# A change to a kernel

A Trainium2 kernel in Tile. Each change is traced through the code before it is run; then its result is given, and at the end why.

## The inputs

From the reference program:

~~~python
D_MODEL = 1024
BATCH = 1
SEQ = 4096
DEPTH = 1
DEC_BATCH = 8
DEC_SEQ = 8
PAST_LEN = 4096
PAGE_SIZE = 128
HEAD_DIM = 64
ATTN_HEADS = D_MODEL // 128
KV_HEADS = max(1, ATTN_HEADS // 4)
Q_PER_KV = ATTN_HEADS // KV_HEADS
ATTN_DIM = ATTN_HEADS * HEAD_DIM
KV_DIM = KV_HEADS * HEAD_DIM
WINDOW = 128
ATTN_BLOCK = WINDOW
MEM_HEADS = 4
MEM_DIM = MEM_HEADS * HEAD_DIM
N_MEM = 256
CONV_DIM = D_MODEL - ATTN_DIM - MEM_DIM
CONV_W = 3
CONV_BUF = CONV_W - 1
MIX_DIM = CONV_DIM + ATTN_DIM + MEM_DIM
IN_DIM = 4 * CONV_DIM + 2 * ATTN_DIM + 2 * KV_DIM + 2 * MEM_DIM
RMS_EPS = 1e-6
kernel_name = "hymba_conv_swa_sink_memxattn_step"
_drawn_inputs = setup_inputs
def setup_inputs(seed: int = 0) -> dict:
    key = jax.random.key(seed)
    ks = jax.random.split(key, 20)
    f32 = jnp.float32
    nrm = lambda k, shp, sc: jax.random.normal(k, shp, f32) * sc
    return {
        "x_prompt": nrm(ks[0], (BATCH, SEQ, D_MODEL), 1.0),
        "x_sample": nrm(ks[1], (DEC_BATCH, DEC_SEQ, D_MODEL), 1.0),
        "mem_prompt": nrm(ks[2], (BATCH, N_MEM, D_MODEL), 1.0),
        "cache_win_k": nrm(ks[3], (DEPTH, DEC_BATCH, WINDOW, KV_HEADS, HEAD_DIM), 1.0),
        "cache_win_v": nrm(ks[4], (DEPTH, DEC_BATCH, WINDOW, KV_HEADS, HEAD_DIM), 1.0),
        "state_conv": nrm(ks[5], (DEPTH, DEC_BATCH, CONV_BUF, CONV_DIM), 1.0),
        "cache_mem_k": nrm(ks[6], (DEPTH, DEC_BATCH, N_MEM, MEM_HEADS, HEAD_DIM), 1.0),
        "cache_mem_v": nrm(ks[7], (DEPTH, DEC_BATCH, N_MEM, MEM_HEADS, HEAD_DIM), 1.0),
        "norm_pre": 1.0 + nrm(ks[8], (DEPTH, D_MODEL), 0.05),
        "norm_post": 1.0 + nrm(ks[9], (DEPTH, D_MODEL), 0.05),
        "norm_mem": 1.0 + nrm(ks[10], (DEPTH, D_MODEL), 0.05),
        "w_in": nrm(ks[11], (DEPTH, D_MODEL, IN_DIM), D_MODEL ** -0.5),
        "conv_w": nrm(ks[12], (DEPTH, CONV_W, CONV_DIM), CONV_W ** -0.5),
        "attn_sinks": nrm(ks[13], (DEPTH, ATTN_HEADS), 0.5),
        "w_mem_kv": nrm(ks[14], (DEPTH, D_MODEL, 2 * MEM_DIM), D_MODEL ** -0.5),
        "w_out": nrm(ks[15], (DEPTH, MIX_DIM, D_MODEL), MIX_DIM ** -0.5),
    }
def setup_inputs(seed=0):
    import zlib
    import numpy as np
    out = dict(_drawn_inputs(seed))
    spreads = {}
    factors = {'attn_sinks': 8.0}
    for name, (base, spread) in spreads.items():
        noise = np.random.default_rng([zlib.crc32(name.encode()), seed]).standard_normal(out[name].shape)
        drawn = base * np.exp(spread * noise) if base else spread * noise
        out[name] = jnp.asarray(drawn.astype(out[name].dtype))
    for name, factor in factors.items():
        out[name] = (out[name] * factor).astype(out[name].dtype)
    return out
~~~

## The kernel

This version passes the check below.

~~~python
from contextlib import ExitStack
import concourse.bass as bass
import concourse.tile as tile
from concourse import mybir
from concourse.masks import make_identity
from concourse._compat import with_exitstack
F32 = mybir.dt.float32
F32R = mybir.dt.float32r
U8 = mybir.dt.uint8
AF = mybir.ActivationFunctionType
ALU = mybir.AluOpType
AX = mybir.AxisListType
P = 128
D = 1024
KT = D // P
HD = 64
NS = 64
NB = 8
N0 = 256
NC = 384
NCH = 11
EPS = 1e-6
SCALE = 0.125
NEG = -3.0e38
def chunk_tokens(c):
    return N0 if c == 0 else NC
def chunk_start(c):
    return 0 if c == 0 else N0 + (c - 1) * NC
def f(ap):
    return ap.bitcast(F32)
@with_exitstack
def hybrid_layer(ctx: ExitStack, tc: tile.TileContext, a: dict):
    nc = tc.nc
    TE, V, S, G, DMA = nc.tensor, nc.vector, nc.scalar, nc.gpsimd, nc.sync
    const = ctx.enter_context(tc.tile_pool(name="const", bufs=1))
    wpool = ctx.enter_context(tc.tile_pool(name="wpool", bufs=12))
    rawpool = ctx.enter_context(tc.tile_pool(name="rawpool", bufs=2))
    tiny = ctx.enter_context(tc.tile_pool(name="tiny", bufs=4))
    ps = ctx.enter_context(tc.tile_pool(name="ps", bufs=1, space=bass.MemoryType.PSUM))
    proj = ctx.enter_context(ExitStack())
    hpool = proj.enter_context(tc.tile_pool(name="hpool", bufs=20))
    xpool = proj.enter_context(tc.tile_pool(name="xpool", bufs=2))
    def psum(tag, name):
        return ps.tile([P, 512], F32, tag=tag, name=name, bufs={"z": 2, "s": 3}.get(tag, 1))
    ident = const.tile([P, P], F32, name="ident")
    make_identity(nc, ident)
    ones = const.tile([P, 1], F32, name="ones")
    V.memset(ones, 1.0)
    mhalf = const.tile([P, 4], F32, name="mhalf")
    G.memset(mhalf, -0.5)
    gpre = const.tile([P, KT], F32, name="gpre")
    DMA.dma_start(gpre, a["gpre"])
    gmem = const.tile([P, KT], F32, name="gmem")
    DMA.dma_start(gmem, a["gmem"])
    convw = const.tile([P, 2, 3], F32, name="convw")
    DMA.dma_start(convw, a["convw"])
    sink = const.tile([P, 8], F32, name="sink")
    DMA.dma_start(sink, a["sinks"].partition_broadcast(P))
    nsink = const.tile([P, 8], F32, name="nsink")
    V.tensor_scalar(nsink, sink, -1.0, None, op0=ALU.mult)
    wmask = const.tile([P, 2, P], U8, name="wmask")
    with tc.tile_pool(name="mload", bufs=1) as ml:
        wmf = ml.tile([P, 2, P], F32, name="wmf")
        DMA.dma_start(wmf, a["wmask"])
        G.tensor_copy(wmask, wmf)
    rall = const.tile([P, 33], F32, name="rall")
    zs = const.tile([P, 14, NS], F32, name="zs")
    mix_s = const.tile([P, 8, NS], F32, name="mix_s")
    mixd = [tc.dram_tile([P, 8, chunk_tokens(c)], F32, name=f"mixd{c}") for c in range(NCH)]
    def split(hi, lo, src, hi_engine=S):
        if hi_engine is S:
            S.copy(hi, src)
        else:
            hi_engine.tensor_copy(hi, src)
        V.tensor_tensor(lo, src, f(hi), op=ALU.subtract)
    def load_weight(src, name):
        w = wpool.tile([P, 2, 1024], F32R, tag="w", name=name)
        for i in range(2):
            cs = slice(512 * i, 512 * i + 512)
            raw = rawpool.tile([P, 512], F32, tag="raw", name=f"{name}r{i}")
            DMA.dma_start(raw, src[:, cs])
            split(w[:, 0, cs], w[:, 1, cs], raw)
        return w
    def prep_load(c, ph):
        ns = NS if c == 0 else 0
        n = ns + chunk_tokens(c)
        xh = []
        for half in range(2):
            t = xpool.tile([P, 4, NC], F32, tag="x", name=f"x{ph}_{c}_{half}")
            src = a["xt0"] if c == 0 else a["xt"][c - 1]
            DMA.dma_start(t[:, :, :n], src[:, 4 * half : 4 * half + 4, :])
            xh.append(t)
        return [xh[k // 4][:, k % 4, :n] for k in range(KT)]
    def col_blocks(c):
        if c == 0:
            return [(32, 0, NS), (0, NS, P), (1, NS + P, P)]
        return [(2 + 3 * (c - 1) + i, i * P, P) for i in range(3)]
    class Prep:
        def __init__(self, c, ph, sqpool=None):
            self.c, self.ph, self.sqpool = c, ph, sqpool
            self.n = (NS if c == 0 else 0) + chunk_tokens(c)
            self.h = []
        def load(self):
            self.x = prep_load(self.c, self.ph)
        def squares(self, ks):
            c, n, x, sqpool = self.c, self.n, self.x, self.sqpool
            for k in ks:
                if k == 0:
                    self.acc = sqpool.tile([P, NC], F32, tag="acc", name=f"acc{c}")
                    S.activation(self.acc[:, :n], x[k], AF.Square)
                else:
                    sq = sqpool.tile([P, NC], F32, tag="sq", name=f"sq{c}_{k}")
                    S.activation(sq[:, :n], x[k], AF.Square)
                    G.tensor_tensor(self.acc[:, :n], self.acc[:, :n], sq[:, :n], op=ALU.add)
        def stats(self):
            c = self.c
            ss = psum("r", f"ss{c}")
            ms = tiny.tile([P, 4], F32, tag="ms", name=f"ms{c}")
            for i, (b, off, w) in enumerate(col_blocks(c)):
                TE.matmul(ss[:w, i : i + 1], self.acc[:, off : off + w], ones, start=True, stop=True)
                V.tensor_scalar(ms[:w, i : i + 1], ss[:w, i : i + 1], 1.0 / D, EPS, op0=ALU.mult, op1=ALU.add)
                G.tensor_tensor(rall[:w, b : b + 1], ms[:w, i : i + 1], mhalf[:w, 0:1], op=ALU.pow)
        def spread(self):
            self.rb = psum("r", f"rb{self.ph}_{self.c}")
            for b, off, w in col_blocks(self.c):
                TE.matmul(self.rb[:, off : off + w], rall[:w, b : b + 1].to_broadcast([w, P]), ident[:w, :w], start=True, stop=True)
        def scale(self, ks):
            for k in ks:
                V.scalar_tensor_tensor(self.x[k], self.x[k], gpre[:, k : k + 1], self.rb[:, : self.n], op0=ALU.mult, op1=ALU.mult)
        def split(self, ks):
            n = self.n
            for k in ks:
                hi = hpool.tile([P, NC], F32R, tag="h", name=f"hi{self.ph}_{self.c}_{k}")
                lo = hpool.tile([P, NC], F32R, tag="h", name=f"lo{self.ph}_{self.c}_{k}")
                split(hi[:, :n], lo[:, :n], self.x[k])
                self.h.append((hi[:, :n], lo[:, :n]))
        def all(self):
            self.load()
            if self.sqpool is not None:
                self.squares(range(KT))
                self.stats()
            self.spread()
            for k in range(KT):
                self.scale([k])
                self.split([k])
    class Pipe:
        def __init__(self):
            self.waiting, self.active = [], []
        def add(self, unit):
            self.waiting.append(unit)
        def tick(self):
            self.active = [u for u in self.active if next(u, None) is not None]
            if self.waiting:
                u = self.waiting.pop(0)
                if next(u, None) is not None:
                    self.active.append(u)
        def drain(self):
            while self.waiting or self.active:
                self.tick()
    def project(h, w, n, name, mid=None):
        z = psum("z", name)
        i = 0
        for k in range(KT):
            if k == KT // 2 and mid is not None:
                mid()
            whi = w[:, 0, k * P : (k + 1) * P]
            wlo = w[:, 1, k * P : (k + 1) * P]
            for l, r in ((whi, h[k][0]), (whi, h[k][1]), (wlo, h[k][0])):
                TE.matmul(z[:, :n], l, r, start=i == 0, stop=i == 3 * KT - 1)
                i += 1
        return z
    def silu_gate(dst, z, n):
        S.activation(dst, z[:, :n], AF.Tanh, scale=0.5)
        V.scalar_tensor_tensor(dst, dst, 1.0, z[:, :n], op0=ALU.add, op1=ALU.mult)
    def stack_q(q0, q1, z, n):
        S.copy(q0[0:64, :n], z[0:64, :n])
        S.copy(q1[64:128, :n], z[64:128, :n])
        V.tensor_tensor(q0[64:128, :n], z[0:64, :n], f(q0[0:64, :n]), op=ALU.subtract)
        V.tensor_tensor(q1[0:64, :n], z[64:128, :n], f(q1[64:128, :n]), op=ALU.subtract)
    wx = [load_weight(a["w_in"][i], f"wx{i}") for i in range(12)]
    with ExitStack() as px:
        kv = px.enter_context(tc.tile_pool(name="memkv", bufs=1))
        qp = px.enter_context(tc.tile_pool(name="xq", bufs=4))
        gp = px.enter_context(tc.tile_pool(name="xg", bufs=2))
        cp = px.enter_context(tc.tile_pool(name="conv", bufs=2))
        pp = px.enter_context(tc.tile_pool(name="xp", bufs=3))
        sqp = px.enter_context(tc.tile_pool(name="sq", bufs=1))
        mk = kv.tile([P, 2, 4, 256], F32R, name="mk")
        mv = kv.tile([P, 2, 2, 256], F32R, name="mv")
        def mem_kv():
            acc = [psum("s", f"mem_acc{m}") for m in range(2)]
            ss = [psum("pv", "mem_ss0"), psum("t", "mem_ss1")]
            for k in range(KT):
                xm = pp.tile([P, 256], F32, tag="p", name=f"xm{k}")
                DMA.dma_start(xm, a["memt"][:, k, :])
                wm = pp.tile([P, 512], F32, tag="pt", name=f"wm{k}", bufs=2)
                DMA.dma_start(wm, a["wmem"][:, k, :])
                sq = sqp.tile([P, NC], F32, tag="sq", name=f"msq{k}")
                S.activation(sq[:, :256], xm, AF.Square)
                for m in range(2):
                    TE.matmul(ss[m][:, 0:1], sq[:, m * P : (m + 1) * P], ones, start=k == 0, stop=k == KT - 1)
                V.tensor_scalar(xm, xm, gmem[:, k : k + 1], None, op0=ALU.mult)
                for m in range(2):
                    TE.matmul(acc[m], xm[:, m * P : (m + 1) * P], wm, start=k == 0, stop=k == KT - 1)
            for m in range(2):
                ms = tiny.tile([P, 4], F32, tag="ms", name=f"mms{m}")
                V.tensor_scalar(ms[:, 0:1], ss[m][:, 0:1], 1.0 / D, EPS, op0=ALU.mult, op1=ALU.add)
                rm = tiny.tile([P, 4], F32, tag="ms", name=f"mrm{m}")
                G.tensor_tensor(rm[:, 0:1], ms[:, 0:1], mhalf[:, 0:1], op=ALU.pow)
                o = pp.tile([P, 512], F32, tag="p", name=f"mkv{m}")
                V.tensor_scalar(o, acc[m], rm[:, 0:1], None, op0=ALU.mult)
                DMA.dma_start(a["o_memk"][m * P : (m + 1) * P, :], o[:, 0:256])
                DMA.dma_start(a["o_memv"][m * P : (m + 1) * P, :], o[:, 256:512])
                split(mv[:, 0, m, :], mv[:, 1, m, :], o[:, 256:512])
                t = psum("t", f"mkt{m}")
                for j in range(2):
                    TE.transpose(t[:, j * P : (j + 1) * P], o[:, j * P : (j + 1) * P], ident)
                for h in range(4):
                    j, r = h // 2, (h % 2) * 64
                    src = t[r : r + 64, j * P : (j + 1) * P]
                    for half in range(2):
                        S.copy(mk[half * 64 : half * 64 + 64, 0, h, m * P : (m + 1) * P], src)
                    for half in range(2):
                        V.tensor_tensor(mk[half * 64 : half * 64 + 64, 1, h, m * P : (m + 1) * P], src,
                                        f(mk[r : r + 64, 0, h, m * P : (m + 1) * P]), op=ALU.subtract)
        def xattn_unit(qs, g, b, off, j):
            s = psum("s", f"xs{b}_{j}")
            s3 = s.rearrange("p (h k) -> p h k", h=2)
            for hh in range(2):
                for part in range(2):
                    TE.matmul(s3[:, hh, :], qs[2 * j + hh][:, off : off + P], mk[:, part, 2 * j + hh, :],
                              start=part == 0, stop=part == 1)
            mx = tiny.tile([P, 4], F32, tag="mx", name=f"xmx{b}_{j}")
            V.tensor_reduce(mx[:, 0:2], s3, axis=AX.X, op=ALU.max)
            nm = tiny.tile([P, 4], F32, tag="nm", name=f"xnm{b}_{j}")
            V.tensor_scalar(nm[:, 0:2], mx[:, 0:2], -SCALE, None, op0=ALU.mult)
            den = tiny.tile([P, 4], F32, tag="den", name=f"xden{b}_{j}")
            p = pp.tile([P, 2, 256], F32, tag="p", name=f"xp{b}_{j}")
            for hh in range(2):
                S.activation(p[:, hh, :], s3[:, hh, :], AF.Exp, bias=nm[:, hh : hh + 1], scale=SCALE,
                             accum_out=den[:, hh : hh + 1])
            rd = tiny.tile([P, 4], F32, tag="rd", name=f"xrd{b}_{j}")
            V.reciprocal(rd[:, 0:2], den[:, 0:2])
            for hh in range(2):
                G.tensor_scalar(p[:, hh, :], p[:, hh, :], rd[:, hh : hh + 1], 1.0, op0=ALU.mult, op1=ALU.mult)
            yield 1
            t = psum("t", f"xt{b}_{j}")
            t4 = t.rearrange("p (kt h q) -> p kt h q", kt=2, h=2)
            for hh in range(2):
                for kt in range(2):
                    TE.transpose(t4[:, kt, hh, :], p[:, hh, kt * P : (kt + 1) * P], ident)
            pt = pp.tile([P, 2, 512], F32R, tag="pt", name=f"xpt{b}_{j}", bufs=2)
            split(pt[:, 0, :], pt[:, 1, :], t)
            yield 1
            o = psum("pv", f"xo{b}_{j}")
            i = 0
            for kt in range(2):
                for vp, q in ((0, 0), (0, 1), (1, 0)):
                    TE.matmul(o[:, 0:256], mv[:, vp, kt, j * P : (j + 1) * P], pt[:, q, kt * 256 : (kt + 1) * 256],
                              start=i == 0, stop=i == 5)
                    i += 1
            for hh in range(2):
                r = slice(hh * 64, hh * 64 + 64)
                V.scalar_tensor_tensor(g[r, j, off : off + P], o[r, hh * P : (hh + 1) * P], 0.5,
                                       g[r, j, off : off + P], op0=ALU.mult, op1=ALU.mult)
        ub_prev = [None, None]
        def conv_stage(c, ct, h, n, ns):
            np_ = n - ns
            z_c = project(h, wx[4 * ct], n, f"zcc{c}_{ct}")
            ub = cp.tile([P, 2 + NC], F32, tag=f"ub{ct}", name=f"ub{c}_{ct}")
            S.copy(ub[:, 2 : 2 + np_], z_c[:, ns:n])
            if ns:
                us = cp.tile([P, NB, 10], F32, tag="us", name=f"us{ct}")
                S.copy(us[:, :, 2:10], z_c[:, :ns].rearrange("p (b t) -> p b t", b=NB))
                DMA.dma_start(us[:, :, 0:2], a["convst"][ct])
                V.memset(ub[:, 0:2], 0.0)
            else:
                m = 2 + chunk_tokens(c - 1)
                V.tensor_copy(ub[:, 0:2], ub_prev[ct][:, m - 2 : m])
            ub_prev[ct] = ub
            yield
            z_h = project(h, wx[1 + 4 * ct], n, f"zch{c}_{ct}")
            V.tensor_tensor(ub[:, 2 : 2 + np_], z_h[:, ns:n], ub[:, 2 : 2 + np_], op=ALU.mult)
            acc = cp.tile([P, NC], F32, tag="cacc", name=f"cacc{c}_{ct}")
            parts = [(ub, acc[:, ns:n], np_, None)]
            if ns:
                V.tensor_tensor(us[:, :, 2:10], z_h[:, :ns].rearrange("p (b t) -> p b t", b=NB), us[:, :, 2:10], op=ALU.mult)
                parts.append((us, acc[:, :ns].rearrange("p (b t) -> p b t", b=NB), 8, 1))
                DMA.dma_start(a["o_convs"][ct], us[:, :, 8:10])
            if c == NCH - 1:
                DMA.dma_start(a["o_convp"][ct], ub[:, np_ : np_ + 2])
            for u, dst, m, batched in parts:
                for i in range(3):
                    src = u[:, :, i : i + m] if batched else u[:, i : i + m]
                    if i == 0:
                        V.tensor_scalar(dst, src, convw[:, ct, 0:1], None, op0=ALU.mult)
                    else:
                        V.scalar_tensor_tensor(dst, src, convw[:, ct, i : i + 1], dst, op0=ALU.mult, op1=ALU.add)
            yield
            th = cp.tile([P, NC], F32, tag="th", name=f"cth{c}_{ct}")
            silu_gate(th[:, :n], project(h, wx[2 + 4 * ct], n, f"zcg{c}_{ct}"), n)
            yield
            z_b = project(h, wx[3 + 4 * ct], n, f"zcb{c}_{ct}")
            V.scalar_tensor_tensor(th[:, :n], z_b[:, :n], 0.5, th[:, :n], op0=ALU.mult, op1=ALU.mult)
            G.tensor_tensor(acc[:, :n], acc[:, :n], th[:, :n], op=ALU.mult)
            DMA.dma_start(mixd[c][:, ct, :], acc[:, ns:n])
            if ns:
                V.tensor_copy(mix_s[:, ct, :], acc[:, :ns])
            yield
        pipe = Pipe()
        prep = Prep(0, "x", sqp)
        prep.all()
        done = None
        for c in range(NCH):
            ns = NS if c == 0 else 0
            n = ns + chunk_tokens(c)
            h = prep.h
            nxt = Prep(c + 1, "x", sqp) if c + 1 < NCH else None
            slot = 0
            for ct in range(2):
                for _ in conv_stage(c, ct, h, n, ns):
                    pipe.tick()
                    if nxt is not None:
                        if slot == 1:
                            nxt.load()
                        if 3 <= slot <= 6:
                            nxt.squares([2 * (slot - 3), 2 * (slot - 3) + 1])
                        if slot == 7:
                            nxt.stats()
                            nxt.spread()
                    slot += 1
            pipe.drain()
            if done is not None:
                done()
            g = gp.tile([P, 2, NC], F32, tag="g", name=f"xg{c}")
            for j in range(2):
                silu_gate(g[:, j, :n], project(h, wx[8 + j], n, f"zmg{c}_{j}"), n)
                if nxt is not None:
                    nxt.scale(range(4 * j, 4 * j + 4))
            if ns:
                V.tensor_copy(zs[:, 12:14, :], g[:, :, :ns])
            if c == 0:
                mem_kv()
            qs = []
            for j in range(2):
                if j == 1 and nxt is not None:
                    nxt.split(range(KT))
                z = project(h, wx[10 + j], n, f"zmq{c}_{j}")
                q0 = qp.tile([P, NC], F32R, tag="q", name=f"xq{c}_{j}0")
                q1 = qp.tile([P, NC], F32R, tag="q", name=f"xq{c}_{j}1")
                stack_q(q0, q1, z, n)
                qs += [q0, q1]
                if ns:
                    S.copy(zs[:, 10 + j, :], z[:, :ns])
            for b, off, w in col_blocks(c):
                if w == P:
                    for j in range(2):
                        pipe.add(xattn_unit(qs, g, b, off, j))
            def done(c=c, g=g, ns=ns, n=n):
                DMA.dma_start(mixd[c][:, 2:4, :], g[:, :, ns:n])
            prep = nxt
        pipe.drain()
        done()
    ww = [load_weight(a["w_in"][12 + i], f"ww{i}") for i in range(10)]
    with ExitStack() as pw:
        kp = pw.enter_context(tc.tile_pool(name="wk", bufs=1))
        qp = pw.enter_context(tc.tile_pool(name="wq", bufs=8))
        gp = pw.enter_context(tc.tile_pool(name="wg", bufs=2))
        vp_ = pw.enter_context(tc.tile_pool(name="wv", bufs=4))
        pp = pw.enter_context(tc.tile_pool(name="wp", bufs=2))
        kst = kp.tile([P, 4, P + NC], F32R, name="kst")
        negs = kp.tile([P, 2, P], F32, name="negs")
        G.memset(negs, NEG)
        V.memset(f(kst[:, :, 0:P]), 0.0)
        v_prev = [None]
        def window_unit(b, off, boff, kvh, qs, g, vt, vt_prev):
            first = b == 0
            sm = pp.tile([P, 4, P], F32, tag="sm", name=f"sm{b}_{kvh}")
            for half in range(2):
                s = psum("s", f"ws{b}_{kvh}_{half}")
                s3 = s.rearrange("p (h k) -> p h k", h=2)
                for hh in range(2):
                    for part in range(2):
                        TE.matmul(s3[:, hh, :], qs[2 * (2 * half + hh) + kvh][:, off : off + P],
                                  kst[:, 2 * kvh + part, boff : boff + 2 * P], start=part == 0, stop=part == 1)
                S.copy(sm[:, 2 * half : 2 * half + 2, :], s3[:, :, P : 2 * P])
                V.copy_predicated(sm[:, 2 * half : 2 * half + 2, :], wmask, negs if first else s3[:, :, 0:P])
            mx = tiny.tile([P, 4], F32, tag="mx", name=f"wmx{b}_{kvh}")
            V.tensor_reduce(mx, sm, axis=AX.X, op=ALU.max)
            nm = tiny.tile([P, 4], F32, tag="nm", name=f"wnm{b}_{kvh}")
            V.scalar_tensor_tensor(nm, mx, -SCALE, nsink[:, 4 * kvh : 4 * kvh + 4], op0=ALU.mult, op1=ALU.min)
            es = tiny.tile([P, 4], F32, tag="es", name=f"wes{b}_{kvh}")
            V.tensor_tensor(es, nm, sink[:, 4 * kvh : 4 * kvh + 4], op=ALU.add)
            S.activation(es, es, AF.Exp)
            den = tiny.tile([P, 4], F32, tag="den", name=f"wden{b}_{kvh}")
            for hh in range(4):
                S.activation(sm[:, hh, :], sm[:, hh, :], AF.Exp, bias=nm[:, hh : hh + 1], scale=SCALE,
                             accum_out=den[:, hh : hh + 1])
            V.tensor_tensor(den, den, es, op=ALU.add)
            rd = tiny.tile([P, 4], F32, tag="rd", name=f"wrd{b}_{kvh}")
            V.reciprocal(rd, den)
            for hh in range(4):
                G.tensor_scalar(sm[:, hh, :], sm[:, hh, :], rd[:, hh : hh + 1], 1.0, op0=ALU.mult, op1=ALU.mult)
            yield 1
            t = psum("t", f"wt{b}_{kvh}")
            for hh in range(4):
                TE.transpose(t[:, hh * P : (hh + 1) * P], sm[:, hh, :], ident)
            pt = pp.tile([P, 2, 4, P], F32R, tag="pt", name=f"wpt{b}_{kvh}")
            t3 = t.rearrange("p (h q) -> p h q", h=4)
            split(pt[:, 0], pt[:, 1], t3)
            steps = []
            if not first:
                pv = pp.tile([P, 2, 4, P], F32R, tag="pv", name=f"wpv{b}_{kvh}")
                for part in range(2):
                    G.affine_select(pv[:, part], f(pt[:, part]), pattern=[[0, 4], [-1, P]], compare_op=ALU.is_gt, fill=0.0,
                                    base=0, channel_multiplier=1)
                steps += [(vt_prev[:, x], pv[:, y]) for x, y in ((0, 0), (0, 1), (1, 0))]
            for part in range(2):
                G.affine_select(pt[:, part], f(pt[:, part]), pattern=[[0, 4], [1, P]], compare_op=ALU.is_ge, fill=0.0,
                                base=0, channel_multiplier=-1)
            steps += [(vt[:, x], pt[:, y]) for x, y in ((0, 0), (0, 1), (1, 0))]
            yield 1
            o = psum("pv", f"wo{b}_{kvh}")
            for i, (l, r) in enumerate(steps):
                TE.matmul(o, l, r.rearrange("p h q -> p (h q)"), start=i == 0, stop=i == len(steps) - 1)
            r = slice(kvh * 64, kvh * 64 + 64)
            V.scalar_tensor_tensor(g[r, :, off : off + P], o[r].rearrange("p (h q) -> p h q", h=4), 0.5,
                                   g[r, :, off : off + P], op0=ALU.mult, op1=ALU.mult)
        pipe = Pipe()
        prep = Prep(0, "w")
        prep.all()
        done = None
        for c in range(NCH):
            ns = NS if c == 0 else 0
            n = ns + chunk_tokens(c)
            last = c == NCH - 1
            h = prep.h
            nxt = Prep(c + 1, "w") if not last else None
            g = gp.tile([P, 4, NC], F32, tag="g", name=f"wg{c}")
            for j in range(4):
                z = project(h, ww[j], n, f"zag{c}_{j}", pipe.tick)
                pipe.tick()
                silu_gate(g[:, j, :n], z, n)
            pipe.drain()
            if done is not None:
                done()
            if ns:
                V.tensor_copy(zs[:, 6:10, :], g[:, :, :ns])
            if nxt is not None:
                nxt.load()
                nxt.spread()
            qs = []
            for j in range(4):
                z = project(h, ww[4 + j], n, f"zq{c}_{j}")
                q0 = qp.tile([P, NC], F32R, tag="q", name=f"wq{c}_{j}0")
                q1 = qp.tile([P, NC], F32R, tag="q", name=f"wq{c}_{j}1")
                stack_q(q0, q1, z, n)
                qs += [q0, q1]
                if ns:
                    S.copy(zs[:, j, :], z[:, :ns])
                if nxt is not None:
                    nxt.scale([2 * j, 2 * j + 1])
            z = project(h, ww[8], n, f"zk{c}")
            if c > 0:
                m = chunk_tokens(c - 1)
                V.tensor_copy(kst[:, :, 0:P], f(kst[:, :, m : m + P]))
            for kvh in range(2):
                src = z[kvh * 64 : kvh * 64 + 64, ns:n]
                m = n - ns
                for half in range(2):
                    S.copy(kst[half * 64 : half * 64 + 64, 2 * kvh, P : P + m], src)
                for half in range(2):
                    V.tensor_tensor(kst[half * 64 : half * 64 + 64, 2 * kvh + 1, P : P + m], src,
                                    f(kst[kvh * 64 : kvh * 64 + 64, 2 * kvh, P : P + m]), op=ALU.subtract)
            if ns:
                S.copy(zs[:, 4, :], z[:, :ns])
            if last:
                kl = pp.tile([P, P], F32, tag="kl", name="kl", bufs=1)
                S.copy(kl, z[:, n - P : n])
                DMA.dma_start(a["o_kp"], kl)
            if nxt is not None:
                nxt.split(range(KT))
            z = project(h, ww[9], n, f"zv{c}")
            vT = pp.tile([P, NC], F32, tag="sm", name=f"vT{c}")
            S.copy(vT[:, :n], z[:, :n])
            if ns:
                V.tensor_copy(zs[:, 5, :], vT[:, :ns])
            if last:
                DMA.dma_start(a["o_vp"], vT[:, n - P : n])
            vts = []
            for b, off, w in col_blocks(c):
                if w == P:
                    t = psum("t", f"vtp{b}")
                    TE.transpose(t[:, 0:P], vT[:, off : off + P], ident)
                    vt = vp_.tile([P, 2, P], F32R, tag="v", name=f"vt{b}")
                    split(vt[:, 0, :], vt[:, 1, :], t[:, 0:P])
                    vts.append(vt)
            i = 0
            for b, off, w in col_blocks(c):
                if w == P:
                    for kvh in range(2):
                        pipe.add(window_unit(b, off, off - ns, kvh, qs, g, vts[i], v_prev[0]))
                    v_prev[0] = vts[i]
                    i += 1
            def done(c=c, g=g, ns=ns, n=n):
                DMA.dma_start(mixd[c][:, 4:8, :], g[:, :, ns:n])
            prep = nxt
        pipe.drain()
        done()
    proj.close()
    wo = [load_weight(a["w_out"][k], f"wo{k}") for k in range(KT)]
    with ExitStack() as py:
        yp = py.enter_context(tc.tile_pool(name="yp", bufs=2))
        sp = py.enter_context(tc.tile_pool(name="sp", bufs=1))
        gpost = sp.tile([P, D], F32, name="gpost")
        DMA.dma_start(gpost, a["gpost"].partition_broadcast(P))
        def y_block(b, i):
            if b == 32:
                m, raw = NS, mix_s
                xsrc, dst = a["x_s"], a["o_ys"]
            else:
                m = P
                c = 0 if b < 2 else 1 + (b - 2) // 3
                off = b * P - chunk_start(c)
                raw = yp.tile([P, 8, P], F32, tag="mix", name=f"mix{b}")
                DMA.dma_start(raw, mixd[c][:, :, off : off + P])
                xsrc, dst = a["x_p"][b * P : (b + 1) * P, :], a["o_yp"][b * P : (b + 1) * P, :]
            xr = yp.tile([P, D], F32, tag="xr", name=f"xr{b}")
            DMA.dma_start(xr[:m], xsrc)
            hi = yp.tile([P, 8, P], F32R, tag="mhi", name=f"mhi{b}")
            lo = yp.tile([P, 8, P], F32R, tag="mlo", name=f"mlo{b}")
            split(hi[:, :, :m], lo[:, :, :m], raw)
            st = tiny.tile([P, 4], F32, tag="ms", name=f"yst{b}")
            y = []
            yn = yp.tile([P, D], F32, tag="yn", name=f"yn{b}")
            for half in range(2):
                acc = psum("z" if i % 2 == 0 else "s", f"y{b}_{half}")
                cs = slice(half * 512, half * 512 + 512)
                j = 0
                for k in range(KT):
                    for l, r in ((hi, 0), (lo, 0), (hi, 1)):
                        TE.matmul(acc[:m], l[:, k, :m], wo[k][:, r, cs], start=j == 0, stop=j == 3 * KT - 1)
                        j += 1
                S.activation(yn[:m, cs], acc[:m], AF.Square, accum_out=st[:m, half : half + 1])
                y.append(acc)
            V.tensor_tensor(st[:m, 2:3], st[:m, 0:1], st[:m, 1:2], op=ALU.add)
            V.tensor_scalar(st[:m, 2:3], st[:m, 2:3], 1.0 / D, EPS, op0=ALU.mult, op1=ALU.add)
            G.tensor_tensor(st[:m, 3:4], st[:m, 2:3], mhalf[:m, 0:1], op=ALU.pow)
            for half in range(2):
                cs = slice(half * 512, half * 512 + 512)
                V.scalar_tensor_tensor(yn[:m, cs], y[half][:m], st[:m, 3:4], gpost[:m, cs], op0=ALU.mult, op1=ALU.mult)
                G.tensor_tensor(yn[:m, cs], yn[:m, cs], xr[:m, cs], op=ALU.add)
            DMA.dma_start(dst, yn[:m])
        def transpose_to(dst, srcs, name):
            t = psum("t", name)
            off = 0
            for s_, r in srcs:
                TE.transpose(t[:r, off : off + P], s_, ident)
                off += P
            S.copy(dst, t[: srcs[0][1], :off])
        def sample_mem(sp):
            km = sp.tile([P, 2, NB, 256], F32, name="skm")
            vm = sp.tile([P, 2, NB, 256], F32, name="svm")
            for j in range(2):
                DMA.dma_start(km[:, j], a["cmk"][j])
                DMA.dma_start(vm[:, j], a["cmv"][j])
            qb = sp.tile([P, 2, NB, 32], F32, name="sqm")
            G.memset(qb, 0.0)
            for j in range(2):
                for hh in range(2):
                    r = slice(hh * 64, hh * 64 + 64)
                    V.tensor_copy(qb[r, j, :, (2 * j + hh) * 8 : (2 * j + hh) * 8 + 8],
                                  zs[r, 10 + j, :].rearrange("p (b t) -> p b t", b=NB))
            s = psum("r", "sms")
            s3 = s.rearrange("p (h k) -> p h k", h=2)
            for b in range(NB):
                rows = slice(32 * (b % 4), 32 * (b % 4) + 32)
                for j in range(2):
                    TE.matmul(s3[rows, b // 4, :], qb[:, j, b, :], km[:, j, b, :], start=j == 0, stop=j == 1,
                              tile_position=(0, 32 * (b % 4)))
            mx = tiny.tile([P, 4], F32, tag="mx", name="smmx")
            V.tensor_reduce(mx[:, 0:2], s3, axis=AX.X, op=ALU.max)
            nm = tiny.tile([P, 4], F32, tag="nm", name="smnm")
            V.tensor_scalar(nm[:, 0:2], mx[:, 0:2], -SCALE, None, op0=ALU.mult)
            den = tiny.tile([P, 4], F32, tag="den", name="smden")
            p = sp.tile([P, 2, 256], F32, name="smp")
            for i in range(2):
                S.activation(p[:, i, :], s3[:, i, :], AF.Exp, bias=nm[:, i : i + 1], scale=SCALE, accum_out=den[:, i : i + 1])
            rd = tiny.tile([P, 4], F32, tag="rd", name="smrd")
            V.reciprocal(rd[:, 0:2], den[:, 0:2])
            for i in range(2):
                V.tensor_scalar(p[:, i, :], p[:, i, :], rd[:, i : i + 1], None, op0=ALU.mult)
            pt = sp.tile([P, 2, 2, P], F32, name="smpt")
            transpose_to(pt.rearrange("p a b c -> p (a b c)"),
                         [(p[:, bh, kt * P : (kt + 1) * P], P) for kt in range(2) for bh in range(2)], "smt")
            o = psum("pv", "smo")
            o4 = o.rearrange("p (j b c) -> p j b c", j=2, b=NB)
            for j in range(2):
                for b in range(NB):
                    for kt in range(2):
                        c0 = 32 * (b % 4)
                        TE.matmul(o4[:, j, b, :], vm[:, kt, b, j * P : (j + 1) * P], pt[:, kt, b // 4, c0 : c0 + 32],
                                  start=kt == 0, stop=kt == 1)
            for j in range(2):
                for hh in range(2):
                    r = slice(hh * 64, hh * 64 + 64)
                    c0 = (2 * j + hh) * 8
                    V.scalar_tensor_tensor(mix_s[r, 2 + j, :].rearrange("p (b t) -> p b t", b=NB), o4[r, j, :, c0 : c0 + 8], 0.5,
                                           zs[r, 12 + j, :].rearrange("p (b t) -> p b t", b=NB), op0=ALU.mult, op1=ALU.mult)
        def sample_window(sp):
            kc = sp.tile([P, NB, P], F32, name="skc")
            vc = sp.tile([P, NB, P], F32, name="svc")
            DMA.dma_start(kc, a["cwk"])
            DMA.dma_start(vc, a["cwv"])
            msk = sp.tile([P, 4, 192], U8, name="smask")
            neg = sp.tile([P, 4, 192], F32, name="sneg")
            DMA.dma_start(neg, a["smask"])
            G.tensor_copy(msk, neg)
            scol = sp.tile([P, 2], F32, name="scol")
            DMA.dma_start(scol[:, 0:1], a["sinkcol"])
            V.tensor_scalar(scol[:, 1:2], scol[:, 0:1], -1.0, None, op0=ALU.mult)
            G.memset(neg, NEG)
            qb = sp.tile([P, NB, 64], F32, name="sqw")
            G.memset(qb, 0.0)
            for j in range(4):
                for kvh in range(2):
                    r = slice(kvh * 64, kvh * 64 + 64)
                    c0 = (kvh * 4 + j) * 8
                    V.tensor_copy(qb[r, :, c0 : c0 + 8], zs[r, j, :].rearrange("p (b t) -> p b t", b=NB))
            vn = sp.tile([64, P], F32, name="svn")
            transpose_to(vn, [(zs[:, 5, :], 64)], "svnt")
            sm = sp.tile([P, 4, 192], F32, name="ssm")
            for half in range(2):
                s = psum("r", f"sws{half}")
                s3 = s.rearrange("p (h k) -> p h k", h=2)
                for i in range(2):
                    pr = 2 * half + i
                    for b2 in range(2):
                        TE.matmul(s3[b2 * 64 : b2 * 64 + 64, i, 0:P], qb[:, 2 * pr + b2, :], kc[:, 2 * pr + b2, :],
                                  start=True, stop=True, tile_position=(0, 64 * b2))
                    TE.matmul(s3[:, i, P:192], qb[:, 2 * pr : 2 * pr + 2, :].rearrange("p b c -> p (b c)"), zs[:, 4, :],
                              start=True, stop=True)
                S.copy(sm[:, 2 * half : 2 * half + 2, :], s3[:, :, 0:192])
            V.copy_predicated(sm, msk, neg)
            mx = tiny.tile([P, 4], F32, tag="mx", name="swmx")
            V.tensor_reduce(mx, sm, axis=AX.X, op=ALU.max)
            nm = tiny.tile([P, 4], F32, tag="nm", name="swnm")
            V.tensor_scalar(nm, mx, -SCALE, scol[:, 1:2], op0=ALU.mult, op1=ALU.min)
            es = tiny.tile([P, 4], F32, tag="es", name="swes")
            S.activation(es, nm, AF.Exp, bias=scol[:, 0:1])
            den = tiny.tile([P, 4], F32, tag="den", name="swden")
            for i in range(4):
                S.activation(sm[:, i, :], sm[:, i, :], AF.Exp, bias=nm[:, i : i + 1], scale=SCALE, accum_out=den[:, i : i + 1])
            V.tensor_tensor(den, den, es, op=ALU.add)
            rd = tiny.tile([P, 4], F32, tag="rd", name="swrd")
            V.reciprocal(rd, den)
            for i in range(4):
                V.tensor_scalar(sm[:, i, :], sm[:, i, :], rd[:, i : i + 1], None, op0=ALU.mult)
            pt = sp.tile([P, 4, P], F32, name="swpt")
            transpose_to(pt.rearrange("p a b -> p (a b)"), [(sm[:, i, 0:P], P) for i in range(4)], "swt0")
            ptn = sp.tile([64, 4, P], F32, name="swptn")
            transpose_to(ptn.rearrange("p a b -> p (a b)"), [(sm[:, i, P:192], 64) for i in range(4)], "swt1")
            o = psum("pv", "swo")
            o3 = o.rearrange("p (b c) -> p b c", b=NB)
            for b in range(NB):
                c0 = (b % 2) * 64
                TE.matmul(o3[:, b, :], vc[:, b, :], pt[:, b // 2, c0 : c0 + 64], start=True, stop=False)
                TE.matmul(o3[:, b, :], vn, ptn[:, b // 2, c0 : c0 + 64], start=False, stop=True)
            for j in range(4):
                for kvh in range(2):
                    r = slice(kvh * 64, kvh * 64 + 64)
                    c0 = (kvh * 4 + j) * 8
                    V.scalar_tensor_tensor(mix_s[r, 4 + j, :].rearrange("p (b t) -> p b t", b=NB), o3[r, :, c0 : c0 + 8], 0.5,
                                           zs[r, 6 + j, :].rearrange("p (b t) -> p b t", b=NB), op0=ALU.mult, op1=ALU.mult)
            DMA.dma_start(a["o_kn"], zs[:, 4:6, :])
            DMA.dma_start(a["o_kc"], a["cwk_nat"])
            DMA.dma_start(a["o_vc"], a["cwv_nat"])
        for i in range(33):
            if i == 4:
                with tc.tile_pool(name="smem", bufs=1) as pool:
                    sample_mem(pool)
            if i == 8:
                with tc.tile_pool(name="swin", bufs=1) as pool:
                    sample_window(pool)
            y_block(i if i < 24 else (32 if i == 24 else i - 1), i)
_OUTS = {
    "o_yp": (4096, 1024), "o_ys": (64, 1024), "o_memk": (256, 256), "o_memv": (256, 256),
    "o_convp": (2, 128, 2), "o_convs": (2, 128, 8, 2), "o_kp": (128, 128), "o_vp": (128, 128),
    "o_kn": (128, 2, 64), "o_kc": (8, 120 * 128), "o_vc": (8, 120 * 128),
}
def _layout(np, i):
    x_p = i["x_prompt"][0]
    x_s = i["x_sample"].reshape(64, 1024)
    def tr(x):
        return x.T.reshape(8, 128, -1).transpose(1, 0, 2)
    o = {}
    o["x_p"], o["x_s"] = x_p, x_s
    o["xt0"] = tr(np.concatenate([x_s, x_p[:256]], 0))
    o["xt"] = np.stack([tr(x_p[256 + 384 * c : 640 + 384 * c]) for c in range(10)])
    w = i["w_in"][0]
    cols = []
    cat = np.arange
    for ct in range(2):
        for base in (256, 512, 768, 0):
            cols.append(base + 128 * ct + cat(128))
    for base in (2560, 2304):
        for j in range(2):
            cols.append(base + 128 * j + cat(128))
    pair = [np.concatenate([64 * j + cat(64), 64 * (j + 4) + cat(64)]) for j in range(4)]
    cols += [1792 + q for q in pair]
    cols += [1024 + q for q in pair]
    cols += [1536 + cat(128), 1664 + cat(128)]
    o["w_in"] = np.stack([w[:, c].reshape(8, 128, 128).transpose(1, 0, 2).reshape(128, 1024) for c in cols])
    rows = np.concatenate([cat(256), 768 + cat(256)] + [256 + q for q in pair])
    o["w_out"] = i["w_out"][0][rows].reshape(8, 128, 1024)
    o["memt"] = tr(i["mem_prompt"][0])
    o["wmem"] = i["w_mem_kv"][0].reshape(8, 128, 512).transpose(1, 0, 2)
    o["gpre"] = i["norm_pre"][0].reshape(8, 128).T
    o["gmem"] = i["norm_mem"][0].reshape(8, 128).T
    o["gpost"] = i["norm_post"][0]
    o["convw"] = i["conv_w"][0].reshape(3, 2, 128).transpose(2, 1, 0)
    o["sinks"] = i["attn_sinks"][0]
    o["sinkcol"] = np.tile(np.repeat(i["attn_sinks"][0], 8), 2).reshape(128, 1)
    o["convst"] = i["state_conv"][0].reshape(8, 2, 2, 128).transpose(2, 3, 0, 1)
    ck, cv = i["cache_win_k"][0], i["cache_win_v"][0]
    o["cwk"] = ck.reshape(8, 128, 128).transpose(2, 0, 1)
    o["cwv"] = cv.reshape(8, 128, 128).transpose(1, 0, 2)
    o["cwk_nat"] = ck[:, 8:].reshape(8, 120 * 128)
    o["cwv_nat"] = cv[:, 8:].reshape(8, 120 * 128)
    o["cmk"] = i["cache_mem_k"][0].reshape(8, 256, 2, 128).transpose(2, 3, 0, 1)
    o["cmv"] = i["cache_mem_v"][0].reshape(8, 2, 128, 256).transpose(1, 2, 0, 3)
    q, k = np.arange(128)[:, None], np.arange(128)[None, :]
    o["wmask"] = np.repeat((k > q)[:, None, :], 2, 1).astype(np.float32)
    row = np.arange(128)
    b2, t = row // 64, row % 8
    bad = np.ones((128, 4, 192), np.float32)
    for pr in range(4):
        bad[:, pr, :128] = np.arange(128)[None, :] <= t[:, None]
        nb, nt = np.arange(64) // 8, np.arange(64) % 8
        bad[:, pr, 128:] = ~((nb[None, :] == 2 * pr + b2[:, None]) & (nt[None, :] <= t[:, None]))
    o["smask"] = bad
    return {k_: np.ascontiguousarray(v_) for k_, v_ in o.items()}
def kernel(**inputs):
    import numpy as _np
    import concourse.bacc as _bacc
    import concourse.tile as _tile
    from concourse import mybir as _mybir
    from concourse.bass_utils import run_bass_kernel_spmd as _run
    lay = _layout(_np, {k: _np.asarray(v) for k, v in inputs.items()})
    nc = _bacc.Bacc("TRN2", target_bir_lowering=False, num_devices=1)
    arrays, args = {}, {}
    for name, arr in lay.items():
        arrays[f"in_{name}"] = arr
        args[name] = nc.dram_tensor(f"in_{name}", arr.shape, _mybir.dt.from_np(arr.dtype), kind="ExternalInput").ap()
    for name, shape in _OUTS.items():
        args[name] = nc.dram_tensor(name, shape, _mybir.dt.float32, kind="ExternalOutput").ap()
    with _tile.TileContext(nc) as tc:
        hybrid_layer(tc, args)
    r = _run(nc, [arrays], core_ids=[0])
    g = {n: _np.asarray(r.results[0][n]) for n in _OUTS}
    kn = g["o_kn"]
    def new_rows(i):
        return kn[:, i].reshape(2, 64, 8, 8).transpose(2, 3, 0, 1)
    win_ks = _np.concatenate([g["o_kc"].reshape(8, 120, 2, 64), new_rows(0)], 1)[None]
    win_vs = _np.concatenate([g["o_vc"].reshape(8, 120, 2, 64), new_rows(1)], 1)[None]
    return (
        g["o_yp"].reshape(1, 4096, 1024),
        g["o_ys"].reshape(8, 8, 1024),
        g["o_kp"].T.reshape(1, 1, 128, 2, 64).copy(),
        g["o_vp"].T.reshape(1, 1, 128, 2, 64).copy(),
        g["o_convp"].transpose(2, 0, 1).reshape(1, 1, 2, 256).copy(),
        g["o_memk"].reshape(1, 1, 256, 4, 64),
        g["o_memv"].reshape(1, 1, 256, 4, 64),
        win_ks,
        win_vs,
        g["o_convs"].transpose(2, 3, 0, 1).reshape(1, 8, 2, 256).copy(),
    )
~~~

## The check

Each version is built for the chip and then run in the instruction-level simulator with its race detector on. The run must end, and the outputs must be finite and agree with the reference within bounds. A version can fail by a data race, a semaphore race, a deadlock, NaN or inf, wrong values, a read of memory that it has not written, or a refusal by the build. The simulator fills memory that was never written with NaN and refuses most reads of bytes that still belong to an earlier tile. Tile gives a tile its slot at its first write; tiles of one tag take their slots in the order in which the code first writes them, while other ready work may be reordered; a deadlock over slots is found when the kernel is built.

## Change 1, to the kernel above

~~~diff
--- before.py
+++ after.py
@@ -366,14 +366,13 @@
         kp = pw.enter_context(tc.tile_pool(name="wk", bufs=1))
         qp = pw.enter_context(tc.tile_pool(name="wq", bufs=8))
         gp = pw.enter_context(tc.tile_pool(name="wg", bufs=2))
-        vp_ = pw.enter_context(tc.tile_pool(name="wv", bufs=4))
+        vp_ = pw.enter_context(tc.tile_pool(name="wv", bufs=8))
         pp = pw.enter_context(tc.tile_pool(name="wp", bufs=2))
-        kst = kp.tile([P, 4, P + NC], F32R, name="kst")
         negs = kp.tile([P, 2, P], F32, name="negs")
         G.memset(negs, NEG)
-        V.memset(f(kst[:, :, 0:P]), 0.0)
         v_prev = [None]
-        def window_unit(b, off, boff, kvh, qs, g, vt, vt_prev):
+        k_prev = None
+        def window_unit(b, off, boff, kvh, qs, kst, g, vt, vt_prev):
             first = b == 0
             sm = pp.tile([P, 4, P], F32, tag="sm", name=f"sm{b}_{kvh}")
             for half in range(2):
@@ -436,34 +435,14 @@
             last = c == NCH - 1
             h = prep.h
             nxt = Prep(c + 1, "w") if not last else None
-            g = gp.tile([P, 4, NC], F32, tag="g", name=f"wg{c}")
-            for j in range(4):
-                z = project(h, ww[j], n, f"zag{c}_{j}", pipe.tick)
-                pipe.tick()
-                silu_gate(g[:, j, :n], z, n)
-            pipe.drain()
-            if done is not None:
-                done()
-            if ns:
-                V.tensor_copy(zs[:, 6:10, :], g[:, :, :ns])
-            if nxt is not None:
-                nxt.load()
-                nxt.spread()
-            qs = []
-            for j in range(4):
-                z = project(h, ww[4 + j], n, f"zq{c}_{j}")
-                q0 = qp.tile([P, NC], F32R, tag="q", name=f"wq{c}_{j}0")
-                q1 = qp.tile([P, NC], F32R, tag="q", name=f"wq{c}_{j}1")
-                stack_q(q0, q1, z, n)
-                qs += [q0, q1]
-                if ns:
-                    S.copy(zs[:, j, :], z[:, :ns])
-                if nxt is not None:
-                    nxt.scale([2 * j, 2 * j + 1])
-            z = project(h, ww[8], n, f"zk{c}")
+            kst = wpool.tile([P, 2, 1024], F32R, tag="w", name=f"kst{c}").rearrange("p a (b k) -> p (a b) k", b=2)
+            z = project(h, ww[0], n, f"zk{c}")
             if c > 0:
                 m = chunk_tokens(c - 1)
-                V.tensor_copy(kst[:, :, 0:P], f(kst[:, :, m : m + P]))
+                V.tensor_copy(kst[:, :, 0:P], f(k_prev[:, :, m : m + P]))
+            else:
+                V.memset(f(kst[:, :, 0:P]), 0.0)
+            k_prev = kst
             for kvh in range(2):
                 src = z[kvh * 64 : kvh * 64 + 64, ns:n]
                 m = n - ns
@@ -478,15 +457,15 @@
                 kl = pp.tile([P, P], F32, tag="kl", name="kl", bufs=1)
                 S.copy(kl, z[:, n - P : n])
                 DMA.dma_start(a["o_kp"], kl)
-            if nxt is not None:
-                nxt.split(range(KT))
-            z = project(h, ww[9], n, f"zv{c}")
-            vT = pp.tile([P, NC], F32, tag="sm", name=f"vT{c}")
+            pipe.tick()
+            z = project(h, ww[1], n, f"zv{c}")
+            vT = pp.tile([P, NC], F32, tag="vT", name=f"vT{c}", bufs=1)
             S.copy(vT[:, :n], z[:, :n])
             if ns:
                 V.tensor_copy(zs[:, 5, :], vT[:, :ns])
             if last:
                 DMA.dma_start(a["o_vp"], vT[:, n - P : n])
+            pipe.tick()
             vts = []
             for b, off, w in col_blocks(c):
                 if w == P:
@@ -495,11 +474,40 @@
                     vt = vp_.tile([P, 2, P], F32R, tag="v", name=f"vt{b}")
                     split(vt[:, 0, :], vt[:, 1, :], t[:, 0:P])
                     vts.append(vt)
+            g = gp.tile([P, 4, NC], F32, tag="g", name=f"wg{c}")
+            for j in range(4):
+                z = project(h, ww[2 + j], n, f"zag{c}_{j}")
+                silu_gate(g[:, j, :n], z, n)
+                pipe.tick()
+                if j == 3 and nxt is not None:
+                    nxt.load()
+                    nxt.spread()
+            if ns:
+                V.tensor_copy(zs[:, 6:10, :], g[:, :, :ns])
+            qs = []
+            for j in range(4):
+                if j == 3 and nxt is not None:
+                    nxt.split(range(KT))
+                z = project(h, ww[6 + j], n, f"zq{c}_{j}")
+                q0 = qp.tile([P, NC], F32R, tag="q", name=f"wq{c}_{j}0")
+                q1 = qp.tile([P, NC], F32R, tag="q", name=f"wq{c}_{j}1")
+                stack_q(q0, q1, z, n)
+                qs += [q0, q1]
+                if ns:
+                    S.copy(zs[:, j, :], z[:, :ns])
+                if nxt is not None and j < 3:
+                    nxt.scale([(0, 1, 2), (3, 4, 5), (6, 7)][j])
+                if j < 2:
+                    pipe.tick()
+                if j == 2:
+                    pipe.drain()
+                    if done is not None:
+                        done()
             i = 0
             for b, off, w in col_blocks(c):
                 if w == P:
                     for kvh in range(2):
-                        pipe.add(window_unit(b, off, off - ns, kvh, qs, g, vts[i], v_prev[0]))
+                        pipe.add(window_unit(b, off, off - ns, kvh, qs, kst, g, vts[i], v_prev[0]))
                     v_prev[0] = vts[i]
                     i += 1
             def done(c=c, g=g, ns=ns, n=n):
@@ -707,9 +715,9 @@
         for j in range(2):
             cols.append(base + 128 * j + cat(128))
     pair = [np.concatenate([64 * j + cat(64), 64 * (j + 4) + cat(64)]) for j in range(4)]
+    cols += [1536 + cat(128), 1664 + cat(128)]
     cols += [1792 + q for q in pair]
     cols += [1024 + q for q in pair]
-    cols += [1536 + cat(128), 1664 + cat(128)]
     o["w_in"] = np.stack([w[:, c].reshape(8, 128, 128).transpose(1, 0, 2).reshape(128, 1024) for c in cols])
     rows = np.concatenate([cat(256), 768 + cat(256)] + [256 + q for q in pair])
     o["w_out"] = i["w_out"][0][rows].reshape(8, 128, 1024)
~~~

### Trace

1. The diff, hunk by hunk.
 - Pool `wv`: `bufs` 4 to 8. The single `kst` in `wk` goes, with its memset. `k_prev = None` is added, and `window_unit` takes `kst` as a parameter.
 - Loop head: the gate and q projections leave. `kst` becomes a per-chunk tile of `wpool`, tag `w`, viewed as four rows of 512. K uses `ww[0]`. The halo copy reads `k_prev`, with a memset for c = 0.
 - `nxt.split` leaves the V step. There is a tick before V, V uses `ww[1]`, `vT` gets its own tag with `bufs=1`, and a tick follows.
 - After the V transposes: gates with `ww[2 + j]` and a tick each, with `nxt.load` and `nxt.spread` at j = 3. Then q with `ww[6 + j]`, `nxt.split` before j = 3, scale groups, two ticks, and drain plus `done` at j = 2. `kst` goes into `pipe.add`.
 - `_layout`: the k and v columns move in front of the gate and q columns.

2. Weight indices. The first 12 column groups are unchanged (8 conv, 4 memory). Then 12 = base 1536 (k), 13 = 1664 (v), 14..17 = 1792 pairs (gate), 18..21 = 1024 pairs (q). `ww[i]` loads `a["w_in"][12 + i]`, so 0, 1, 2..5 and 6..9 match the new uses. `w_out` uses only `pair`, which is still defined. Closed.

3. Shape of the new `kst`. The tile is [P, 2, 1024], and `"p a (b k) -> p (a b) k"` with b = 2 gives k = 512. Strides are 1024 for a and 512 for b, so the four rows form one uniform step of 512 elements. P + NC = 512 fits exactly. Row 2*kvh + part reaches 3 at most. All partitions come from dim 0. The dtype is still F32R, and `f(...)` keeps the element size.

4. Are all bytes of each new `kst` written before they are read?
 - c = 0: the memset writes columns 0..127 of all four rows. K writes P..P+256, so 128..383. Units have off - ns = 0 and 128, reading 0..255 and 128..383. Columns 384..511 stay unwritten and unread.
 - c = 1: m = 256, and the halo reads `k_prev` 256..383, which are the last 128 tokens of chunk 0. K writes 128..511. The last unit has boff = 256 and reads 256..511.
 - c = 2..10: m = 384, and the halo reads 384..511, all written in the previous chunk.
 The line `k_prev = kst` follows the copy, so the copy sees the old tile. Both hi and lo rows are copied. Closed.

5. Slots of tag `w`: 12. All 12 `wx` tiles are last read in the x phase. The 10 `ww` tiles take ten, `kst0` and `kst1` take two. Does `kst2` find a slot? `ww0..9` are each read in every chunk through c = 10, so none is released by then. The candidate is `kst0`. Its last readers are the halo copy into `kst1` (start of chunk 1) and stage one of chunk 0's four units. These are all issued during chunk 1, before `kst2`'s first write at the start of chunk 2. A middle trip: `kst5` needs `kst3`, whose six units are started in chunk 4 and whose halo copy is at the start of chunk 4. The last: `kst10` needs `kst8`, in the same way.

6. Step 5 requires that an out-of-turn slot is usable: `kst0` is released while the older `ww0` is live. A strict rotation would give `kst2` the slot of `ww0` and stall for ever. Tile's scheduler takes slots from a free pool, and a tag's tiles share its slots with no fixed index per tile. Under that rule `kst0`'s slot serves. The printed kernel has no other tag with such mixed lifetimes, so some risk stays. Afterwards `wo0..7` come in code order after every `ww` and `kst` read, so they find slots.

7. The pipe. Chunks 1 and later add six units of three stages; chunk 0 adds four. Ticks in chunk c: after zk (1), after zv (2), four gates (3..6), q0 (7), q1 (8), then drain. Unit i starts at tick i + 1, so all six first stages are issued by tick 6.

8. Tag `q`, 8 slots. `wq{c}_00` is first written by `stack_q` at j = 0, needing an old q tile to be free. Old q tiles are read only in stage one through `qs[...]`, issued by tick 6, before this write. No read of an old q comes later than the write that needs its slot. Closed by the tick at gate j = 3.

9. Tag `v`, 8 slots. When `vts` of chunk c are written, live tiles are the last of c-2 (as `vt_prev`), three of c-1, and three new: 7. Units still waiting need only those of c-1 and the last of c-2. Earlier ones were last read by units drained in chunk c-1. With 8 slots in turn, a new tile takes the place of the one eight before. For the third tile of chunk c this is the second of c-2 when all chunks have three, and it is free. With 4 slots this would have stalled; the new count covers it.

10. Other tags across ticks. `sm` (2): written in stage one, last read in stage two; each tick advances active units before starting a new one, so the older `sm` is read out before a third is needed. `pt` and `pv` (2 each) live from stage two to stage three and are covered the same way. PSUM `t`, `s` and `pv` (bank) are each used up within one stage. The `vtp` transposes use `t` between ticks, and `split` empties it. `vT` at one slot is read by the transposes, the `zs` copy and the last DMA before the next chunk writes it.

11. Tag `h`, 20 slots. `nxt.split` writes 16 tiles with 4 free, before `project(h, ww[9], ...)` in code order. Can the projection proceed while the splits wait? It needs a `z` bank: the two prior are `zq_1` and `zq_2`, whose readers (`stack_q`, the zs copy) precede the split. TensorE reads h[0] first and releases pairs as k advances; splits then continue. No edge leads from that projection back to the late split tiles. `stack_q` for j = 3 follows the splits on ScalarE and VectorE, and the projection does not wait on it. No cycle.

12. Prep order. `nxt.load` at gate j = 3 reuses `x` slots whose old readers were the splits of the previous chunk. `rb` takes bank `r` after the previous `rb`'s scales. Scale groups (0,1,2), (3,4,5), (6,7) cover all eight before the split at j = 3. `rall` for every block was filled in the x phase.

13. `g` and `done`. Tag `g` has 2 slots; `wg{c}` needs `wg{c-2}`, whose DMA was issued by `done` in chunk c-1 at j = 2. At c, `done` still names chunk c-1's closure, since it is redefined after the q loop, and it comes after `pipe.drain()`, so all g writes precede the DMA. `zs[:, 6:10]` is copied from g before chunk 0's units alter it. After the loop, the final drain and `done()` cover chunk 10.

14. Space per partition: minus 8192 for the old `kst`, plus 4 × 1024 for `v`, plus 1536 for `vT`; a net fall of 2560 bytes. PSUM tags are unchanged: 2 + 3 + 1 + 1 + 1 = 8 banks.

15. New operands. The halo copy goes SBUF to SBUF on VectorE with F32R output from an F32 view, same partitions. It reads one tile and writes another, so the halo copy no longer has to wait for readers of the same buffer. Arithmetic is unaltered.

16. Weighing. No fault was found. The riskiest new access is the first write of `kst2` in tag `w`, where a stall would be a deadlock; it closes with two spare slots of `bufs=12`, free-pool allocation and the drain at j = 2. Next is the q reuse, closed by six ticks before the first `stack_q`. The forecast is a pass, with what doubt remains on deadlock.

Verdict before the run: it passes the check (chance of passing: 88 in 100).

### Result

The version passed the check.

## Why change 1 passed

A near version read memory that it had not written, or went out of bounds:

~~~text
RuntimeError: Attempt to read data for sbuf tensor wg0_7675 (id: 954) accessed memory that's potentially conflicting with
  - xg10_6982 (line 335, id: 850)
  - xq10_01_7063 (line 350, id: 852)
~~~

From that version to this one (the hunks that bear on the fault; one other is left out):

~~~diff
--- before.py
+++ after.py
@@ -467,8 +467,27 @@
                 DMA.dma_start(a["o_vp"], vT[:, n - P : n])
             pipe.tick()
+            vts = []
+            for b, off, w in col_blocks(c):
+                if w == P:
+                    t = psum("t", f"vtp{b}")
+                    TE.transpose(t[:, 0:P], vT[:, off : off + P], ident)
+                    vt = vp_.tile([P, 2, P], F32R, tag="v", name=f"vt{b}")
+                    split(vt[:, 0, :], vt[:, 1, :], t[:, 0:P])
+                    vts.append(vt)
+            g = gp.tile([P, 4, NC], F32, tag="g", name=f"wg{c}")
+            for j in range(4):
+                z = project(h, ww[2 + j], n, f"zag{c}_{j}")
+                silu_gate(g[:, j, :n], z, n)
+                pipe.tick()
+                if j == 3 and nxt is not None:
+                    nxt.load()
+                    nxt.spread()
+            if ns:
+                V.tensor_copy(zs[:, 6:10, :], g[:, :, :ns])
             qs = []
-            vts = []
             for j in range(4):
-                z = project(h, ww[2 + j], n, f"zq{c}_{j}")
+                if j == 3 and nxt is not None:
+                    nxt.split(range(KT))
+                z = project(h, ww[6 + j], n, f"zq{c}_{j}")
                 q0 = qp.tile([P, NC], F32R, tag="q", name=f"wq{c}_{j}0")
                 q1 = qp.tile([P, NC], F32R, tag="q", name=f"wq{c}_{j}1")
@@ -477,21 +496,12 @@
                 if ns:
                     S.copy(zs[:, j, :], z[:, :ns])
-                if j == 0:
-                    for b, off, w in col_blocks(c):
-                        if w == P:
-                            t = psum("t", f"vtp{b}")
-                            TE.transpose(t[:, 0:P], vT[:, off : off + P], ident)
-                            vt = vp_.tile([P, 2, P], F32R, tag="v", name=f"vt{b}")
-                            split(vt[:, 0, :], vt[:, 1, :], t[:, 0:P])
-                            vts.append(vt)
-                if j < 3:
+                if nxt is not None and j < 3:
+                    nxt.scale([(0, 1, 2), (3, 4, 5), (6, 7)][j])
+                if j < 2:
                     pipe.tick()
-            pipe.drain()
-            if done is not None:
-                done()
-            if nxt is not None:
-                nxt.load()
-                nxt.spread()
-            g = gp.tile([P, 4, NC], F32, tag="g", name=f"wg{c}")
+                if j == 2:
+                    pipe.drain()
+                    if done is not None:
+                        done()
             i = 0
             for b, off, w in col_blocks(c):
@@ -501,14 +511,4 @@
                     v_prev[0] = vts[i]
                     i += 1
-            for j in range(4):
-                if j == 3 and nxt is not None:
-                    nxt.split(range(KT))
-                z = project(h, ww[6 + j], n, f"zag{c}_{j}")
-                silu_gate(g[:, j, :n], z, n)
-                if nxt is not None and j < 3:
-                    nxt.scale([(0, 1, 2), (3, 4, 5), (6, 7)][j])
-                pipe.tick()
-            if ns:
-                V.tensor_copy(zs[:, 6:10, :], g[:, :, :ns])
             def done(c=c, g=g, ns=ns, n=n):
                 DMA.dma_start(mixd[c][:, 4:8, :], g[:, :, ns:n])
~~~

The easiest place to break is the third stage of `window_unit`, which reads all four gate rows through `g[r, :, off : off + P]`. Here every `silu_gate(g[:, j, :n], z, n)` of a chunk is traced before that chunk's `pipe.add(...)`, and its units start only with the next chunk's ticks or, for chunk 10, with the final `pipe.drain()`. All four rows are therefore written before the first read.

The near version added the units first and ticked inside the gate loop. Its tick after j = 0 started unit 0, after j = 1 ran stage two, and after j = 2 ran stage three, with `g[:, 3, ...]` unwritten. The message fits: a read of `wg0` met bytes still belonging to `xg10` and `xq10_01`, tiles of the closed x phase. It names no reading instruction, but the stage-three `V.scalar_tensor_tensor` is the only read of `wg0` that the near version places before one of the rows it reads is written; the copy to `zs` and the DMA in `done` come after the whole gate loop.

The deciding rule, a read must follow the write in code order and unwritten bytes still belong to the earlier tile, comes from the stated check and the message. The other risk, tag `w`, holds because ten `ww` tiles leave two of 12 slots, and `kst{c-2}` has its last reads traced in chunk c-1, before `kst{c}` is written.

On a chip. No chip run of this version is shown, and a pass in the simulator leaves that open.

The trace in hindsight. The forecast was right. Steps 5 and 6 decided it for tag `w`, and the pass settles their doubt that the slot of `kst0` can serve `kst2` while older `ww` tiles live; step 6 leaned on the allocator's free pool. Steps 7 and 13 give the tick order and the g slots but never test whether all four rows of `g` are written before a unit reads them, the fault of the near version. Step 9 is false in "this is the second of c-2": the third tile of chunk c is `vt{b}` with b = 3c+1, and eight before it is b = 3c-7, the first of c-2. Its count of 7 live tiles stands.

To carry over. When gate projections are moved relative to `pipe.add` and `pipe.tick`, count the ticks to the stage that reads the whole gate tile and check that every row is written before that tick.
